# A change to a kernel

A Trainium2 kernel in Tile for eight cores. Each change is traced through the code before it is run; then its result is given, and at the end why.

## The inputs

From the reference program:

~~~python
D_MODEL = 1024
BATCH = 1
SEQ = 2048
DEPTH = 1
CHUNK = 64
HEAD_DIM = 64
CONV_GROUPS = 8
CONV_DIM = CONV_GROUPS * HEAD_DIM
RWKV_HEADS = 8
RWKV_DIM = RWKV_HEADS * HEAD_DIM
MIX_DIM = CONV_DIM + RWKV_DIM
CONV_K = 3
DECAY_RANK = 64
ICLR_RANK = 64
GATE_RANK = 160
D_FF = 2816
RWKV_COLS = 3 * RWKV_DIM + DECAY_RANK + ICLR_RANK + GATE_RANK
IN_COLS = 3 * CONV_DIM + RWKV_COLS
RMS_EPS = 1e-6
GN_EPS = HEAD_DIM * 1e-5
kernel_name = 'hybrid_shortconv_rwkv7_convffn_block'
_drawn_inputs = setup_float32
def setup_float32(seed: int = 0) -> dict:
    key = jax.random.key(0)
    ks = iter(jax.random.split(key, 32))
    nrm = lambda shape, s: jax.random.normal(next(ks), shape, jnp.float32) * s
    L = DEPTH
    return {
        'x': jax.random.normal(next(ks), (BATCH, SEQ, D_MODEL), jnp.float32),
        'pre_mix_g': 1.0 + nrm((L, D_MODEL), 0.02),
        'w_in': nrm((L, D_MODEL, IN_COLS), D_MODEL ** -0.5),
        'conv_a_w': nrm((L, CONV_K, CONV_DIM), 0.5),
        'shift_mu': jax.random.uniform(next(ks), (L, RWKV_COLS), jnp.float32),
        'w0': jax.random.uniform(next(ks), (L, RWKV_DIM), jnp.float32, -6.0, 0.0),
        'w2': nrm((L, DECAY_RANK, RWKV_DIM), 0.1),
        'a0': nrm((L, RWKV_DIM), 0.1),
        'a2': nrm((L, ICLR_RANK, RWKV_DIM), ICLR_RANK ** -0.5),
        'g2': nrm((L, GATE_RANK, RWKV_DIM), GATE_RANK ** -0.5),
        'k_k': 0.85 + nrm((L, RWKV_DIM), 0.02),
        'k_a': 1.0 + nrm((L, RWKV_DIM), 0.02),
        'r_k': nrm((L, RWKV_HEADS, HEAD_DIM), 0.1),
        'lnx_w': 1.0 + nrm((L, RWKV_DIM), 0.02),
        'lnx_b': nrm((L, RWKV_DIM), 0.01),
        'w_out': nrm((L, MIX_DIM, D_MODEL), MIX_DIM ** -0.5),
        'post_mix_g': 1.0 + nrm((L, D_MODEL), 0.02),
        'pre_ffn_g': 1.0 + nrm((L, D_MODEL), 0.02),
        'w_up': nrm((L, D_MODEL, 2 * D_FF), D_MODEL ** -0.5),
        'ffn_conv_w': nrm((L, CONV_K, 2 * D_FF), 0.5),
        'ffn_conv_b': nrm((L, 2 * D_FF), 0.01),
        'w_down': nrm((L, D_FF, D_MODEL), D_FF ** -0.5),
        'post_ffn_g': 1.0 + nrm((L, D_MODEL), 0.02),
    }
def setup_float32(seed=0):
    import zlib
    import numpy as np
    out = dict(_drawn_inputs(seed))
    spreads = {}
    factors = {'w2': 3.252,
     'a0': 3.448,
     'k_k': 15.791,
     'k_a': 5.65,
     'lnx_w': 6.178,
     'lnx_b': 29.639,
     'post_mix_g': 3.467,
     'pre_ffn_g': 3.44,
     'ffn_conv_b': 5.976,
     'post_ffn_g': 17.191}
    for name, (base, spread) in spreads.items():
        noise = np.random.default_rng([zlib.crc32(name.encode()), seed]).standard_normal(out[name].shape)
        drawn = base * np.exp(spread * noise) if base else spread * noise
        out[name] = __import__('jax').numpy.asarray(drawn.astype(out[name].dtype))
    for name, factor in factors.items():
        out[name] = (out[name] * factor).astype(out[name].dtype)
    return out
def setup_inputs():
    return {k: jnp.asarray(v).astype(jnp.bfloat16) for k, v in setup_float32(0).items()}
~~~

## The kernel

This version passes the check below. Parts that the changes do not touch are left out, as marked.

~~~python
import numpy as np
import ml_dtypes
import concourse.bass as bass
from concourse import mybir
from concourse.replica_groups import get_cc_xor_peer_info
BF = mybir.dt.bfloat16
F32 = mybir.dt.float32
ACT = mybir.ActivationFunctionType
ALU = mybir.AluOpType
NCORE = 8
TOK = 256
NIN = 260
NM = 258
LN2 = 0.6931471805599453
def input_shard_spec():
    return {}
C_ID, C_IST, C_CST, C_BON, C_MA, C_MR, C_MP, C_SC, C_ONE, C_END = (
    0, 128, 192, 256, 384, 448, 512, 576, 832, 960)
def _consts():
    c = np.zeros((128, C_END), np.float32)
    c[:, C_ID:C_ID + 128] = np.eye(128)
    i64 = np.eye(64)
# ... lines 23 to 34 left out
def _pidtab():
    tb = np.zeros((8, 128, 17), np.float32)
    for p in range(8):
        tb[p, :, 0] = float(p > 0)
        tb[p, :, 1 + p] = 1.0
        if p > 0:
            tb[p, :, 9 + p - 1] = 1.0
    return tb.reshape(8 * 128, 17)
def kernel(tc, ins, outs):
    nc = tc.nc
    out = outs[0]
    V, S, G, P = nc.vector, nc.scalar, nc.gpsimd, nc.tensor
    cst_d = nc.inline_tensor(_consts(), name="cst_tab")
    pid_d = nc.inline_tensor(_pidtab(), name="pid_tab")
    def mm(o, l, r, start=True, stop=True):
        return P.matmul(o, l, r, start=start, stop=stop, skip_group_check=True)
    def bc(ap, n):
        return ap.unsqueeze(2).to_broadcast(list(ap.shape) + [n])
# ... lines 53 to 55 left out
    wpool = es.enter_context(tc.sbuf_pool(name="wpool", bufs=8))
    mid = contextlib.ExitStack()
    psA = mid.enter_context(tc.psum_pool(name="psA", bufs=1))
    A = mid.enter_context(tc.sbuf_pool(name="A", bufs=1))
# ... lines 60 to 64 left out
    x_tm = [A0.tile([128, 1024], BF, name=f"x_tm{i}") for i in range(2)]
    x_h = A0.tile([4, 1024], BF, name="x_h")
    pm = pers.tile([128, 17], F32, name="pm")
    cst = pers.tile([128, C_END], BF, name="cst")
    par1 = pers.tile([128, 128], BF, name="par1")
    par = pers.tile([128, 128], BF, name="par")
# ... lines 71 to 84 left out
    w2p = pers.tile([128, 512], BF, name="w2p")
    a2p = pers.tile([128, 512], BF, name="a2p")
    g2a = pers.tile([128, 512], BF, name="g2a")
    g2b = pers.tile([32, 512], BF, name="g2b")
    V.memset(w2p[64:128, :], 0.0)
    V.memset(a2p[0:64, :], 0.0)
    def prow(eng, t, base, row, name, src, n):
        eng.dma_start(out=t[row:row + n, :], in_=src.rearrange("(n p) -> n p", p=128))
        off[name] = base + row
# ... lines 94 to 103 left out
    def wload(src, shape, pool=wpool, tag="w", bufs=8):
        t = pool.tile([128, 4096], BF, name="wslot", tag=tag, bufs=bufs)
        n = shape[0] * shape[1]
        v = t[:, 0:n].rearrange("p (a b) -> p a b", b=shape[1])
        nc.sync.dma_start(out=v, in_=src)
        return v
    w_in = ins["w_in"][0].rearrange("(k p) c -> p k c", p=128)
    WL = wload(w_in[:, :, 3072:3360], (8, 288))
    nc.sync.dma_start(out=w2p[0:64, :], in_=ins["w2"][0])
    nc.sync.dma_start(out=a2p[64:128, :], in_=ins["a2"][0])
    Wk = wload(w_in[:, :, 2048:2560], (8, 512))
    Wr = wload(w_in[:, :, 1536:2048], (8, 512))
    Wv = wload(w_in[:, :, 2560:3072], (8, 512))
    nc.sync.dma_start(out=g2a[:], in_=ins["g2"][0, 0:128, :])
    nc.sync.dma_start(out=g2b[:], in_=ins["g2"][0, 128:160, :])
    wgate = []
    def late(src):
        t = wpool.tile([128, 4096], BF, name="wslot", tag="w", bufs=8)
        v = t[:].rearrange("p (a b) -> p a b", b=512)
        wgate.append((v, src))
        return v
    WgB = late(w_in[:, :, 0:512])
    WhA = late(w_in[:, :, 1024:1536])
    WgC = late(w_in[:, :, 512:1024])
    w_o = ins["w_out"][0].rearrange("(k p) c -> p k c", p=128)
    WO = [late(w_o[:, :, i * 512:(i + 1) * 512]) for i in range(2)]
# ... lines 130 to 134 left out
    pf = pers.tile([128, 80], F32, name="pf")
    pd = pers.tile([128, 64], F32, name="pd")
    fc = pers.tile([128, 176], F32, name="fc")
    xT = pers.tile([128, 8, NM], BF, name="xT")
    yT = pers.tile([128, 8, NM], BF, name="yT")
    every = pers.tile([128, 8, 528], BF, name="every")
    mine = pers.tile([128, 528], BF, name="mine")
    ohI = pers.tile([128, 16, 64], BF, name="ohI")
    def PF(name, i):
        return pf[:, off[name] + i:off[name] + i + 1]
    def pm_tile(name="mmp"):
        return psA.tile([128, 512], F32, name=name, tag="ps", bufs=8)
    def pw_tile(name="wkp"):
        return psA.tile([128, 512], F32, name=name, tag="ps", bufs=8)
    xnT = A.tile([128, 8, NIN], BF, name="xnT")
    rkb = A.tile([128, 4, 128], BF, name="rkb")
    sqs = A0.tile([128, 1024], BF, name="sqs")
    xn = [A0.tile([128, 1024], BF, name=f"xn{i}") for i in range(2)]
    xm = A0.tile([4, 1024], BF, name="xm")
    eps_r = pers.tile([128, 1], F32, name="eps_r")
    V.memset(eps_r[:], 1e-6)
    def AF(*args, **kw):
        with tc.issue_after(first.ins):
            return S.activation(*args, **kw)
    pt = psA.tile([128, 32], BF, name="pt", tag="ps", bufs=8)
    P.transpose(pt[:], par1[0:32, :], ident[0:32, 0:32])
    V.tensor_copy(pf[:, 0:32], pt[:])
    mu0 = off["mu"]
    V.tensor_scalar(xm[:], x_h[:], pm[0:4, 0:1], None, ALU.mult)
    tph = psA.tile([128, 8, 4], BF, name="tph", tag="ps", bufs=8)
    for k in range(8):
        P.transpose(tph[:, k, :], xm[:, k * 128:(k + 1) * 128], ident[0:4, 0:4])
    xhT = A0.tile([128, 8, 4], F32, name="xhT")
    V.tensor_copy(xhT[:], tph[:])
    xhq = A0.tile([128, 8, 4], BF, name="xhq")
# ... lines 170 to 173 left out
    rh = A0.tile([128, 8], F32, name="rh")
    with tc.manual_schedule(engines={mybir.EngineType.Activation}):
        for i in range(2):
            s1 = A0.tile([128, 4], F32, name=f"s1_{i}")
            AF(sqs[:], x_tm[i][:], ACT.Square, scale=1.0 / 32, accum_out=s1[:, 0:1])
            AF(s1[:, 1:2], s1[:, 0:1], ACT.Ln, bias=eps_r[:])
            AF(s1[:, 2:3], s1[:, 1:2], ACT.Exp, scale=-0.5)
            V.tensor_scalar(xn[i][:], x_tm[i][:], s1[:, 2:3], None, ALU.mult)
        AF(rh[:, 0:4], psh[:, 0:4], ACT.Ln, scale=1.0 / 1024, bias=eps_r[:])
        rmsx = AF(rh[:, 4:8], rh[:, 0:4], ACT.Exp, scale=-0.5)
        tload = S.preload_act_table_set("sigmoid_and_others")
    V.tensor_copy(xT[:, :, 0:2], xhT[:, :, 2:4])
    V.tensor_tensor(xhT[:], xhT[:], bc(pf[:, 0:8], 4), ALU.mult)
    V.tensor_tensor(xnT[:, :, 0:4], xhT[:], rh[:, 4:8].unsqueeze(1).to_broadcast([128, 8, 4]), ALU.mult)
    V.tensor_scalar(pd[:, 0:15], pf[:, mu0:mu0 + 15], -1.0, 1.0, ALU.mult, ALU.add)
    def xT_part(i):
        for hf in range(2):
            tp = psA.tile([128, 4, 128], BF, name="tp", tag="ps", bufs=8)
            for k in range(4):
                kk_ = hf * 4 + k
                P.transpose(tp[:, k, :], x_tm[i][:, kk_ * 128:(kk_ + 1) * 128], ident)
            V.tensor_copy(xT[:, hf * 4:hf * 4 + 4, 2 + i * 128:130 + i * 128], tp[:])
    def xnT_part(i):
        for hf in range(2):
            tp = psA.tile([128, 4, 128], BF, name="tp", tag="ps", bufs=8)
            for k in range(4):
                kk_ = hf * 4 + k
                P.transpose(tp[:, k, :], xn[i][:, kk_ * 128:(kk_ + 1) * 128], ident)
            V.tensor_tensor(xnT[:, hf * 4:hf * 4 + 4, 4 + i * 128:132 + i * 128], tp[:],
                            bc(pf[:, hf * 4:hf * 4 + 4], 128), ALU.mult)
    xnT_part(0)
    xnT_part(1)
# ... lines 206 to 209 left out
    A1 = e1.enter_context(tc.sbuf_pool(name="A1", bufs=1, reuse_waits="tile"))
    def proj(w, c0, n):
        ps = pm_tile()
        for k in range(8):
            last = mm(ps[0:n, 0:NIN], w[:, k, c0:c0 + n], xnT[:, k, :], k == 0, k == 7)
        proj.last = last
        return ps
    def shifted(w, c0, n, mi, dst, dve=False):
        ps = proj(w, c0, n)
        t = A1.tile([128, NM], BF, name="sh", tag="sh", bufs=4)
        if dve:
            V.tensor_scalar(t[0:n, :], ps[0:n, 1:1 + NM], pf[0:n, mu0 + mi:mu0 + mi + 1], None, ALU.mult)
        else:
            S.activation(t[0:n, :], ps[0:n, 1:1 + NM], ACT.Copy, scale=pf[0:n, mu0 + mi:mu0 + mi + 1])
        V.scalar_tensor_tensor(dst, ps[0:n, 2:2 + NM], pd[0:n, mi:mi + 1], t[0:n, :], ALU.mult, ALU.add)
    tanhs = []
    def gate_act(fn, o, i_, **kw):
        with tc.issue_after(tload.ins):
            tanhs.append(S.activation(o, i_, fn, **kw))
    manual = contextlib.ExitStack()
    manual.enter_context(tc.manual_schedule(engines={mybir.EngineType.PE}))
    lo = A1.tile([128, NM], BF, name="lo")
    shifted(WL, 0, 128, 12, lo[:])
    gate_mm = proj.last
    gdq = [A1.tile([128, NM], BF, name="gdq0"), A1.tile([32, NM], BF, name="gdq1")]
    shifted(WL, 128, 128, 13, gdq[0][:])
# ... lines 236 to 238 left out
    sz = A1.tile([128, 4, TOK], F32, name="sz")
    sa = A1.tile([128, 4, NM], BF, name="sa")
    g = A.tile([128, 4, NM], BF, name="g")
    for i in range(4):
        ps = pw_tile()
        mm(ps[:, 0:NM], w2p[:, i * 128:(i + 1) * 128], lo[:])
        gate_act(ACT.Sigmoid, sz[:, i, :], ps[:, 2:NM], bias=PF("w0", i))
        ps = pw_tile()
        mm(ps[:, 0:NM], a2p[:, i * 128:(i + 1) * 128], lo[:])
        gate_act(ACT.Sigmoid, sa[:, i, :], ps[:, 0:NM], bias=PF("a0", i))
    for i in range(2):
        gate_act(ACT.Sigmoid, gdq[i][:], gdq[i][:])
    with contextlib.ExitStack() as st_:
        for t_ in tanhs:
            st_.enter_context(tc.issue_after(t_.ins))
        lnexp = S.preload_act_table_set("natural_log_exp_and_others")
    def AE(*args, **kw):
        with tc.issue_after(lnexp.ins):
            return S.activation(*args, **kw)
    kkb = A.tile([128, 4, 128], BF, name="kkb")
    def params2():
        pt = psA.tile([128, 48], BF, name="pt", tag="ps", bufs=8)
        P.transpose(pt[:], par[0:48, :], ident[0:48, 0:48])
        V.tensor_copy(pf[:, 32:80], pt[:])
        V.tensor_tensor(pd[:, 32:36], pf[:, off["kk"]:off["kk"] + 4], pf[:, off["kk"]:off["kk"] + 4], ALU.mult)
        V.tensor_scalar(pd[:, 28:32], pf[:, off["ka"]:off["ka"] + 4], -1.0, 1.0, ALU.mult, ALU.add)
        for i in range(4):
            V.tensor_scalar(kkb[:, i, :], bones, pd[:, 32 + i:33 + i], None, ALU.mult)
    def params3():
        for i in range(4):
            V.tensor_scalar(rkb[:, i, :], bones, PF("rk", i), None, ALU.mult)
    r = A.tile([128, 4, NM], BF, name="r")
    k = A1.tile([128, 4, NM], BF, name="k")
    v = A.tile([128, 4, NM], BF, name="v")
    bbg = A.tile([128, 4, NM], BF, name="bbg")
    gE = A.tile([128, 4, 4], F32, name="gE")
    Yl = A.tile([128, 4, NM], BF, name="Yl")
    Rt = A.tile([128, 4, NM], BF, name="Rt")
    bias_rn = A.tile([128, 1], F32, name="brn")
    V.memset(bias_rn[:], 16 * LN2)
    HP = [dict() for _ in range(4)]
    j4 = lambda ap: ap.rearrange("p (j t) -> p j t", t=64)
    HB = [slice(0, 64), slice(64, 128)]
    def mb(c0, n):
        return cst[:, c0:c0 + n].unsqueeze(1).to_broadcast([128, 4, n])
    def t1(name, dt=BF, n=TOK, bufs=2):
        return A1.tile([128, n], dt, name=name, tag=name, bufs=bufs)
    DEC = 0.60653065971263342
    def proj_k(i):
        shifted(Wk, i * 128, 128, 4 + i, k[:, i, :], i < 2)
    def scan(i):
        c = t1("c", F32)
        V.tensor_tensor_scan(c[:], cst[:, C_SC:C_SC + 256], sz[:, i, :], 0.0, ALU.mult, ALU.add)
        c3 = j4(c[:])
        E1 = A1.tile([128, 4, 65], BF, name=f"E1_{i}")
        G.memset(E1[:, :, 0:1], 1.0)
        E3 = t1("E3", bufs=4)
        AE(E3[:], c[:], ACT.Exp, scale=DEC)
        AE(E1[:, :, 1:65], c3, ACT.Exp, scale=-DEC)
        AE(gE[:, i, :], c3[:, :, 63], ACT.Exp, scale=-DEC)
        dI = A1.tile([128, TOK], BF, name=f"dI{i}")
        gEb = bc(gE[:, i, :], 64)
        G.tensor_tensor(j4(dI[:]), ist.unsqueeze(1).to_broadcast([128, 4, 64]), gEb, ALU.mult)
        HP[i].update(E1=E1, E3=E3, dI=dI, gEb=gEb)
    def ksquare(i):
        ksq = t1("ksq")
        G.tensor_tensor(ksq[:], k[:, i, 2:NM], k[:, i, 2:NM], ALU.mult)
        HP[i]["ksq"] = ksq
    def prep_k(i):
        d = HP[i]
        E1, E3, gEb = d["E1"], d["E3"], d["gEb"]
        ps = pw_tile()
        mm(ps[:, 0:TOK], kkb[:, i, :], d["ksq"][:])
        ln = t1("ln", F32)
        V.tensor_scalar(ln[:], ps[:, 0:TOK], 1e-24, None, ALU.max)
        AE(ln[:], ln[:], ACT.Ln, scale=float(2.0 ** 32))
        rn = t1("rn")
        AE(rn[:], ln[:], ACT.Exp, scale=-0.5, bias=bias_rn[:])
        kn = t1("kn")
        V.scalar_tensor_tensor(kn[:], k[:, i, 2:NM], PF("kk", i), rn[:], ALU.mult, ALU.mult)
        AR = A.tile([128, 4, 2, 64], BF, name=f"AR{i}")
        Bf, Kf, Bg, Kg, kna = t1("Bf", bufs=4), t1("Kf", bufs=4), t1("Bg", bufs=4), t1("Kg", bufs=4), t1("kna")
# ... lines 321 to 323 left out
        k4 = t1("k4", n=NM, bufs=4)
        V.tensor_scalar(k4[:], sa[:, i, :], PF("ka", i), pd[:, 28 + i:29 + i], ALU.mult, ALU.add)
        V.tensor_tensor(k4[:], k4[:], k[:, i, :], ALU.mult)
        V.tensor_tensor(Kf[:], k4[:, 2:NM], E3[:], ALU.mult)
# ... lines 328 to 330 left out
    def prep_r(i):
        d = HP[i]
        shifted(Wr, i * 128, 128, i, r[:, i, :])
        V.tensor_tensor(d["AR"][:, :, 1, :], j4(r[:, i, 2:NM]), d["E1"][:, :, 1:65], ALU.mult)
    def prep_v(i):
        shifted(Wv, i * 128, 128, 8 + i, v[:, i, :])
    def scores(i):
        d = HP[i]
        AR, Bf, Kf = d["AR"], d["Bf"], d["Kf"]
        QTB = A.tile([128, 4, 2, 64], BF, name=f"QTB{i}")
        MM_ = A.tile([128, 4, 2, 64], BF, name=f"MM{i}")
        PP = A1.tile([128, 4, 64], BF, name=f"PP{i}", bufs=2)
        QT = A1.tile([128, 4, 2, 64], BF, name=f"QT{i}", bufs=2)
# ... lines 344 to 354 left out
        V.tensor_tensor(PP[:], s3, mb(C_MP, 64), ALU.mult)
        V.tensor_tensor(QT[:, :, 1, :], QTB[:, :, 0, :], mb(C_IST, 64), ALU.add)
        for j in range(4):
            for b in HB:
# ... lines 359 to 363 left out
    def tokmaj(i):
        d = HP[i]
        AR, Bg, Kg, k4 = d["AR"], d["Bg"], d["Kg"], d["k4"]
        VB = A.tile([128, 2, 4, 64], BF, name=f"VB{i}")
        RX = A.tile([128, 3, 4, 64], BF, name=f"RX{i}")
# ... lines 369 to 384 left out
    def bonus_a(i):
        rk = t1("rkk", n=NM)
        G.tensor_tensor(rk[:], r[:, i, :], HP[i]["k4"][:], ALU.mult)
        HP[i]["rkk"] = rk
    def bonus_b(i):
        ps = pw_tile()
        mm(ps[:, 0:NM], rkb[:, i, :], HP[i]["rkk"][:])
        bb = t1("bb", n=NM)
        V.tensor_tensor(bb[:], ps[:, 0:NM], v[:, i, :], ALU.mult)
        V.tensor_scalar(bb[:], bb[:], PF("lb", i), None, ALU.add)
        G.tensor_tensor(bbg[:, i, :], bb[:], g[:, i, :], ALU.mult)
        G.tensor_scalar(g[:, i, :], g[:, i, :], PF("lw", i), None, ALU.mult)
    def mv(i):
        d = HP[i]
        pv = pw_tile()
        pv3 = pv[:, 0:256].rearrange("p (j c) -> p j c", c=64)
        for j in range(4):
            for b in HB:
                mm(pv3[b, j], d["MM"][b, j, 0, :], d["VB"][b, 0, j, :])
        S.copy(d["RX"][:, 0], pv3)
    def level(i, lev):
        d = HP[i]
        QT, PP = d["QT"], d["PP"]
# ... lines 408 to 412 left out
        if lev == 0:
            QTB = d["QTB"]
# ... lines 415 to 418 left out
            PPn = A1.tile([128, 4, 64], BF, name=f"PP{i}", bufs=2)
            V.tensor_copy(PPn[:], l23)
            S.copy(QT[:, :, 0, :], l13[:, :, 0, :])
            d["PP"] = PPn
            return
        for j in range(4):
            for b in HB:
                if lev < 4:
                    mm(l13[b, j], PP[b, j, :], QT[b, j], True, False)
                else:
                    mm(l13[b, j, 1, :], PP[b, j, :], QT[b, j, 1, :], True, False)
                mm(l13[b, j, 1, :], ist[b, :], QT[b, j, 1, :], False, True)
                if lev < 5:
                    mm(l23[b, j], QT[b, j, 0, :], PP[b, j, :])
        QTn = A1.tile([128, 4, 2, 64], BF, name=f"QT{i}", bufs=2)
        if lev < 4:
            S.copy(QTn[:].rearrange("p j q c -> p (j q c)"), l1[:])
        else:
            (S.copy if i % 2 == 0 else V.tensor_copy)(QTn[:, :, 1, :], l13[:, :, 1, :])
        if lev < 5:
            PPn = A1.tile([128, 4, 64], BF, name=f"PP{i}", bufs=2)
            (V.tensor_copy if lev < 4 or i % 2 == 0 else S.copy)(PPn[:], l23)
            d["PP"] = PPn
        d["QT"] = QTn
    def fin_x(i):
        d = HP[i]
        QT, RX = d["QT"], d["RX"]
        xp = pw_tile()
        xp4 = xp[:].rearrange("p (j q c) -> p j q c", j=4, c=64)
        XW = A.tile([128, 4, 2, 64], BF, name=f"XW{i}")
        for j in range(4):
            for b in HB:
                mm(xp4[b, j], QT[b, j, 1, :], RX[b, 0:2, j, :])
        S.copy(XW[:].rearrange("p j q c -> p (j q c)"), xp[:])
        d["XW"] = XW
    def fin_g(i):
        d = HP[i]
        XW, VB, AR, QTB = d["XW"], d["VB"], d["AR"], d["QTB"]
        gp = pw_tile()
        gp3 = gp[:].rearrange("p (q j c) -> p q j c", q=2, c=64)
        GT = A.tile([128, 4, 64], BF, name=f"GT{i}")
        Re = A.tile([128, 4, 64], BF, name=f"Re{i}")
# ... lines 461 to 467 left out
    fcr = [pers.tile([88, 128], BF, name=f"fcr{i}") for i in range(2)]
    fcw = ins["ffn_conv_w"][0].rearrange("k (n p) -> (k n) p", p=128)
    nc.sync.dma_start(out=fcr[0][:], in_=fcw[0:88, :])
    nc.sync.dma_start(out=fcr[1][0:44, :], in_=fcw[88:132, :])
    nc.sync.dma_start(out=fcr[1][44:88, :], in_=ins["ffn_conv_b"][0].rearrange("(n p) -> n p", p=128))
    gpb = pers.tile([128, 1024], BF, name="gpb")
    nc.sync.dma_start(out=gpb[:], in_=ins["post_ffn_g"][0:1, :].to_broadcast([128, 1024]))
    for v_, src in wgate:
        dma = nc.sync.dma_start(out=v_, in_=src)
        tc.add_manual_dep(dma.ins, gate_mm.ins.name, mybir.DependencyInfo(
            mybir.DependencyClass.Sync, mybir.DependencyReason.DATA), reason="conv weights behind the first projection")
    def gate(i):
        ps = pw_tile()
        mm(ps[:, 0:NM], g2a[:, i * 128:(i + 1) * 128], sgd[0][:], True, False)
        mm(ps[:, 0:NM], g2b[:, i * 128:(i + 1) * 128], sgd[1][:], False, True)
        S.copy(g[:, i, :], ps[:, 0:NM])
# ... lines 484 to 538 left out
    zer = A.tile([128, 512], BF, name="zer")
    V.memset(zer[:], 0.0)
    part = A.tile([128, 8, NM], BF, name="part")
    sqx = part
    for dt in range(8):
        G.tensor_tensor(sqx[:, dt, :], xT[:, dt, :], xT[:, dt, :], ALU.mult)
    cv = {}
    def conv_b(i):
        ps = proj(WgB, i * 128, 128)
        gB = A.tile([128, NIN], BF, name="gB", tag="gB", bufs=2)
        S.copy(gB[:], ps[:, 0:NIN])
        cv["gB"] = gB
    def conv_h(i):
        ps = proj(WhA, i * 128, 128)
        u = A.tile([128, NIN], BF, name="u", tag="u", bufs=2)
        V.tensor_tensor(u[:], ps[:, 0:NIN], cv["gB"][:], ALU.mult)
        t0 = A.tile([128, NM], BF, name="t0", tag="t0", bufs=1)
        t1_ = A.tile([128, NM], BF, name="t1", tag="t1", bufs=1)
        t2 = A.tile([128, NM], BF, name="t2", tag="t2", bufs=1)
        V.tensor_scalar(t0[:], u[:, 0:NM], PF("ca", i), None, ALU.mult)
        V.tensor_scalar(t1_[:], u[:, 1:1 + NM], PF("ca", 4 + i), None, ALU.mult)
        V.tensor_scalar(t2[:], u[:, 2:2 + NM], PF("ca", 8 + i), None, ALU.mult)
        V.tensor_tensor(t1_[:], t1_[:], t2[:], ALU.add)
        V.tensor_tensor(t0[:], t0[:], t1_[:], ALU.add)
        cv["t0"] = t0
    def conv_c(i):
        ps = proj(WgC, i * 128, 128)
        V.tensor_tensor(yT[:, i, :], ps[:, 2:2 + NM], cv["t0"][:], ALU.mult)
    def half_out(dt):
        ps = pm_tile()
        for e in range(4):
            mm(ps[:, 0:NM], WO[dt // 4][:, e, (dt % 4) * 128:(dt % 4 + 1) * 128], yT[:, e, :], e == 0, e == 3)
        S.copy(part[:, dt, :], ps[:, 0:NM])
    fillers = []
# ... lines 573 to 575 left out
    def fill(n):
        for _ in range(min(n, len(fillers))):
            f, i = fillers.pop(0)
            f(i)
# ... lines 580 to 591 left out
    for j in range(4):
        if j < 3:
            Sst[j] = [A.tile([128, 2, 128], BF, name=f"Sst{q}", bufs=3) for q in range(2)]
        prv = Sst.get(j - 1)
        for q in range(2):
            sp = pw_tile()
            sp3 = sp[:, 0:256].rearrange("p (i n) -> p i n", i=2)
            for e in range(2):
                i = 2 * q + e
                d = HP[i]
                for b in HB:
# ... lines 603 to 608 left out
                    elif j < 3:
                        mm(sp3[b, e, 64:128], d["GT"][b, j, :], prv[q][b, e, 64:128])
                    else:
                        mm(sp3[b, e, 64:128], prv[q][b, e, 64:128], d["GT"][b, j, :])
            cp = V.tensor_copy if q == 0 else S.copy
            if j < 3:
                cp(Sst[j][q][:], sp3)
            else:
                cp(mv_[:, 0, 2 * q:2 * q + 2], sp3[:, :, 64:128])
                cp(mv_[:, 1, 2 * q:2 * q + 2], sp3[:, :, 0:64])
        if j < 3:
            fill(1)
    def outputs(op3, j, c0):
        for i in range(4):
            d = HP[i]
            for b in HB:
                mm(op3[b, 0, i], d["XW"][b, j, 0, :], d["QTB"][b, j, 1, c0:], True, False)
                mm(op3[b, 0, i], d["VB"][b, 0, j, :], d["MM"][b, j, 1, c0:], False, j == 0)
                if j > 0:
                    mm(op3[b, 0, i], Sst[j - 1][i // 2][b, i % 2, 0:64], d["Re"][b, j, c0:], False, True)
                    mm(op3[b, 1, i], Sst[j - 1][i // 2][b, i % 2, 64:128], d["Re"][b, j, c0:])
    op = pw_tile()
    op3 = op[:, 0:16].rearrange("p (q i t) -> p q i t", q=2, t=2)
    outputs(op3, 3, 62)
    V.tensor_copy(mh[:, 1], op3[:, 0])
    V.tensor_copy(mh[:, 0], op3[:, 1])
    with tc.collective(replica_groups=[list(range(8))], shared_outs=[every[:]], sems=1) as cc:
        (recv,) = cc.sems
        inc = cc.remote_dma_broadcast_einops(every[:], mine[:], remote_sem=recv, repeat="R p f -> S p R f")
        cc.wait_inc(recv, inc, acquire=[every[:]])
    for j in range(4):
        op = pw_tile()
# ... lines 641 to 643 left out
        if j == 0:
            for i in range(4):
                G.tensor_copy(Rt[:, i, 2:66], HP[i]["Re"][:, 0, :])
        else:
            S.copy(Rt[:, :, 2 + j * 64:66 + j * 64], op3[:, 1])
    S0 = A.tile([128, NM], F32, name="S0")
    ps0 = pm_tile()
    for dt in range(8):
        mm(ps0[:, 0:NM], ones, sqx[:, dt, :], dt == 0, dt == 7)
    S.copy(S0[:], ps0[:, 0:NM])
    fill(len(fillers) - 9)
    for i in range(2):
        pt2 = psA.tile([128, 128], BF, name="pt2", tag="ps", bufs=8)
# ... lines 657 to 659 left out
    e2 = contextlib.ExitStack()
    A2 = e2.enter_context(tc.sbuf_pool(name="A2", bufs=1, reuse_waits="tile"))
    eps_gn = A2.tile([128, 1], F32, name="eps_gn")
    V.memset(eps_gn[:], 64e-5)
    hal = A2.tile([128, 16], F32, name="hal")
    hb = A2.tile([128, 16], BF, name="hb")
    hm = A2.tile([128, 8, 16], F32, name="hm")
# ... lines 667 to 670 left out
    def select(n, Sc):
        for q in range(2):
            for b in HB:
                mm(sel[b, 128 * q:128 * q + 128], ohI[b, 1 + n, :], Sc[q][b], False, False)
                if n < 6:
                    mm(sel[b, 256 + 128 * q:384 + 128 * q], ohI[b, 9 + n, :], Sc[q][b], False, False)
    for n in range(1, 7):
        Sx = [A2.tile([128, 2, 64], BF, name=f"Sx{q}", bufs=3) for q in range(2)]
        for q in range(2):
# ... lines 680 to 683 left out
            for e in range(2):
                for b in HB:
                    mm(p3[b, e], ev[b, n, 0, 2 * q + e, :], Sc[q][b, e, :], False, True)
            (V.tensor_copy if q == 0 else S.copy)(Sx[q][:], p3)
        select(n - 1, Sc)
        fill(1)
        Sc = [t[:] for t in Sx]
    V.tensor_tensor(hm[:], every[:, :, 512:528], bc(pm[:, 9:17], 16), ALU.mult)
    V.tensor_reduce(hal[:], hm[:].rearrange("p r c -> p c r"), mybir.AxisListType.X, ALU.add)
    V.tensor_copy(hb[:], hal[:])
    V.tensor_copy(Yl[:, :, 0:2], hb[:, 8:16].rearrange("p (i c) -> p i c", c=2))
    select(6, Sc)
    SS = A2.tile([128, 2, 4, 64], BF, name="SS")
# ... lines 697 to 700 left out
    for i in range(4):
        ps = pw_tile()
# ... lines 703 to 706 left out
        ysq = A2.tile([128, NM], BF, name="ysq", tag="ysq", bufs=4)
        S.activation(ysq[:], ps[:, 0:NM], ACT.Square)
        yc = A2.tile([128, NM], BF, name="yc", tag="yc", bufs=4)
        V.tensor_tensor(yc[:], ps[:, 0:NM], g[:, i, :], ALU.mult)
        ycs.append(yc)
        ysqs.append(ysq)
    fill(len(fillers))
    for i in range(4):
# ... lines 715 to 717 left out
        lnv = A2.tile([128, NM], F32, name="lnv", tag="lnv", bufs=4)
        AE(lnv[:], ps2[:, 0:NM], ACT.Ln, scale=1.0 / 64, bias=eps_gn[:])
        rs = A2.tile([128, NM], BF, name="rs", tag="rs", bufs=4)
        AE(rs[:], lnv[:], ACT.Exp, scale=-0.5)
        V.tensor_tensor(yc[:], yc[:], rs[:], ALU.mult)
        V.tensor_tensor(yT[:, 4 + i, :], yc[:], bbg[:, i, :], ALU.add)
    m_ = A2.tile([128, 8, NM], BF, name="m_")
    evf = every[:].rearrange("p r f -> p (r f)")
    h = evf[:, 0:8 * NM].rearrange("p (k c) -> p k c", c=NM)
    hn = evf[:, 8 * NM:16 * NM].rearrange("p (k c) -> p k c", c=NM)
    sums = [pw_tile(f"sum{e}") for e in range(3)]
    owp = {}
    def outp(dt, es_):
        if dt not in owp:
            owp[dt] = pm_tile()
            mm(owp[dt][:, 0:NM], ident, part[:, dt, :], True, False)
        for e in es_:
            mm(owp[dt][:, 0:NM], WO[dt // 4][:, 4 + e, (dt % 4) * 128:(dt % 4 + 1) * 128], yT[:, 4 + e, :], False, e == 3)
    sq_t = {}
    def evac(dt):
        ps = owp.pop(dt)
        sq1 = A2.tile([128, NM], BF, name="sq1", bufs=3)
        sq2 = A2.tile([128, NM], BF, name="sq2", bufs=3)
        xm_ = A2.tile([128, NM], BF, name="xmm", bufs=3)
        S.activation(sq1[:], ps[:, 0:NM], ACT.Square)
        V.tensor_scalar(m_[:, dt, :], ps[:, 0:NM], PF("post", dt), None, ALU.mult)
        S.activation(sq2[:], m_[:, dt, :], ACT.Square)
        V.tensor_tensor(xm_[:], m_[:, dt, :], xT[:, dt, :], ALU.mult)
        sq_t[dt] = (sq1, sq2, xm_)
    def sumup(dt):
        for e in range(3):
            mm(sums[e][:, 0:NM], ones, sq_t[dt][e][:], dt == 0, dt == 7)
    for e in range(3):
        outp(0, [e])
# ... lines 752 to 759 left out
        sumup(dt - 2)
    sumup(6)
    sumup(7)
    def rstd(src, name):
        lnm = A2.tile([128, NM], F32, name="lnm" + name)
        AE(lnm[:], src, ACT.Ln, scale=1.0 / 1024, bias=eps_r[:])
        rr = A2.tile([128, NM], BF, name="rr" + name)
        return rr, AE(rr[:], lnm[:], ACT.Exp, scale=-0.5)
    r1, _ = rstd(sums[0][:, 0:NM], "a")
    w_ = A2.tile([128, NM], F32, name="ssw")
    V.tensor_tensor(w_[:], sums[1][:, 0:NM], r1[:], ALU.mult)
    V.scalar_tensor_tensor(w_[:], sums[2][:, 0:NM], 2.0, w_[:], ALU.mult, ALU.add)
    V.tensor_tensor(w_[:], w_[:], r1[:], ALU.mult)
    V.tensor_tensor(w_[:], w_[:], S0[:], ALU.add)
    V.tensor_scalar(w_[:], w_[:], 0.0, None, ALU.max)
    r2, last = rstd(w_[:], "b")
    with tc.issue_after(last.ins):
        S.preload_act_table(ACT.Gelu_apprx_tanh)
    V.tensor_scalar(r2[:, 0:2], r2[:, 0:2], pm[:, 0:1], None, ALU.mult)
    hps = []
    for dt in range(8):
        E_ = G if dt >= 6 else V
        t = A2.tile([128, NM], BF, name="t", tag="t", bufs=3)
        E_.tensor_tensor(t[:], m_[:, dt, :], r1[:], ALU.mult)
        E_.tensor_tensor(h[:, dt, :], t[:], xT[:, dt, :], ALU.add)
        hp_ = A2.tile([128, NM], BF, name="hp", tag="hp", bufs=8)
        S.activation(hp_[:], h[:, dt, :], ACT.Copy, scale=PF("pref", dt))
        hps.append(hp_)
    for dt in range(8):
        V.tensor_tensor(hn[:, dt, :], hps[dt][:], r2[:], ALU.mult)
    e2.close()
    mid.close()
    w_up = ins["w_up"][0].rearrange("(k p) c -> p k c", p=128)
    w_dn = ins["w_down"][0].rearrange("(k p) c -> p k c", p=128)
    psB = es.enter_context(tc.psum_pool(name="psB", bufs=1, reuse_waits="tile"))
    B = es.enter_context(tc.sbuf_pool(name="B", bufs=1, reuse_waits="tile"))
    htm = B.tile([128, 2, 1024], BF, name="htm")
    gact = B.tile([128, 22, TOK], BF, name="gact")
    def conv(ps, fi):
        t0 = B.tile([128, TOK], F32, name="c0", tag="c0", bufs=4)
        S.activation(t0[:], ps[:, 2:NM], ACT.Identity, scale=fc[:, 88 + fi:89 + fi], bias=fc[:, 132 + fi:133 + fi])
        t1 = B.tile([128, TOK], F32, name="c1", tag="c1", bufs=4)
        V.scalar_tensor_tensor(t1[:], ps[:, 1:257], fc[:, 44 + fi:45 + fi], t0[:], ALU.mult, ALU.add)
        t2 = B.tile([128, TOK], BF, name="c2", tag="c2", bufs=6)
        V.scalar_tensor_tensor(t2[:], ps[:, 0:256], fc[:, fi:fi + 1], t1[:], ALU.mult, ALU.add)
        return t2
    WUg = {}
    WUu = {}
    DN = {}
    for q in range(6):
        n = 512 if q < 5 else 256
        WUg[q] = wload(w_up[:, :, q * 512:q * 512 + n], (8, n))
        WUu[q] = wload(w_up[:, :, 2816 + q * 512:2816 + q * 512 + n], (8, n))
    for q in range(6):
        n = 4 if q < 5 else 2
        DN[q] = wload(w_dn[:, q * 4:q * 4 + n, :], (n, 1024), B, f"dn{q}", 1)
    def upmm(w, c0):
        ps = psB.tile([128, 512], F32, name="up", tag="up", bufs=4)
        for kq in range(8):
            mm(ps[:, 0:NM], w[:, kq, c0:c0 + 128], hn[:, kq, :], kq == 0, kq == 7)
        return ps
    for fi in range(22):
        q, c0 = fi // 4, (fi % 4) * 128
        pg = upmm(WUg[q], c0)
        tg = conv(pg, fi)
        pu = upmm(WUu[q], c0)
        tu = conv(pu, 22 + fi)
        gl = B.tile([128, TOK], BF, name="gl", tag="gl", bufs=3)
        S.activation(gl[:], tg[:], ACT.Gelu_apprx_tanh)
        G.tensor_tensor(gact[:, fi, :], gl[:], tu[:], ALU.mult)
        if fi in (4, 6):
            i = (fi - 4) // 2
            tp = psB.tile([128, 8, 128], BF, name="tpb", tag="dn", bufs=2)
            for kq in range(8):
                P.transpose(tp[:, kq, :], h[:, kq, 2 + i * 128:130 + i * 128], ident)
            S.copy(htm[:, i, :].rearrange("p (k c) -> p k c", c=128), tp[:])
    negb = B.tile([128, 1], F32, name="negb")
    G.memset(negb[:], -0.5)
    fe = [wpool.tile([128, 4096], BF, name="fe", tag="w")[:].rearrange("p (r c) -> p r c", r=8) for _ in range(4)]
    for f_ in fe:
        V.memset(f_[:, 1:8, :], 0.0)
    oo = [B.tile([128, 512], BF, name=f"oo{q}") for q in range(4)]
    outv = out[0].rearrange("(r q p) c -> q p r c", q=2, p=128)
    with tc.collective(replica_groups=[list(range(8))], shared_outs=fe, sems=4) as cc:
        for i in range(2):
            pd_ = psB.tile([128, 1024], F32, name="dn", tag="dn", bufs=2)
            def down(hf, kq):
                mm(pd_[:, hf * 512:hf * 512 + 512], gact[:, kq, i * 128:(i + 1) * 128],
                   DN[kq // 4][:, kq % 4, hf * 512:hf * 512 + 512], kq == 0, kq == 21)
            if i == 0:
                for hf in range(2):
                    for kq in range(20):
                        down(hf, kq)
            for hf in range(2):
                for kq in range(20 if i == 0 else 0, 22):
                    down(hf, kq)
            junk = B.tile([128, 1024], BF, name="junk", tag="junk", bufs=2)
            sx = B.tile([128, 6], F32, name="sx", tag="sx", bufs=2)
            yg = B.tile([128, 1024], BF, name="yg", tag="yg", bufs=2)
            hs = [slice(0, 512), slice(512, 1024)]
            for hf in range(2):
                S.activation(junk[:, hs[hf]], pd_[:, hs[hf]], ACT.Square,
                             scale=1.0 / 32, accum_out=sx[:, hf:hf + 1])
                V.tensor_tensor(yg[:, hs[hf]], pd_[:, hs[hf]], gpb[:, hs[hf]], ALU.mult)
                if hf == 0:
                    V.tensor_scalar(sx[:, 3:4], sx[:, 0:1], 1e-6, None, ALU.add)
            V.tensor_tensor(sx[:, 2:3], sx[:, 1:2], sx[:, 3:4], ALU.add)
            G.tensor_tensor(sx[:, 4:5], sx[:, 2:3], negb[:], ALU.pow)
            V.scalar_tensor_tensor(oo[2 * i][:], yg[:, hs[0]], sx[:, 4:5], htm[:, i, hs[0]], ALU.mult, ALU.add)
            t = B.tile([128, 512], BF, name="ot", tag="ot", bufs=2)
            S.activation(t[:], yg[:, hs[1]], ACT.Copy, scale=sx[:, 4:5])
            V.tensor_tensor(oo[2 * i + 1][:], t[:], htm[:, i, hs[1]], ALU.add)
            for hf in range(2):
                q = 2 * i + hf
                for arm in tc.SwitchCoreId([mybir.EngineType.Pool], n=128):
                    r_ = arm.logical % 8
                    base = arm.logical - r_
                    if r_:
                        to = get_cc_xor_peer_info(arm.logical, r_)
                        cc.remote_dma(fe[q][:, r_, :], oo[q][:], remote_sem=cc.sems[q], pid=to.peer_pid,
                                      routing_id=to.peer_routing_id, dma_engine_mask=to.peer_dma_mask)
                    else:
                        total = sum(bin(get_cc_xor_peer_info(base + e, e).peer_dma_mask).count("1") for e in range(1, 8))
                        if q == 0:
                            cc.wait_entry_barrier(synchronizes=fe)
                        cc.wait_inc(cc.sems[q], total, acquire=[fe[q]])
    for q in range(4):
        i, cs = q // 2, slice((q % 2) * 512, (q % 2) * 512 + 512)
        nc.sync.dma_start(out=outv[i][:, 0, cs], in_=oo[q][:])
        nc.sync.dma_start(out=outv[i][:, 1:8, cs], in_=fe[q][:, 1:8, :])
    manual.close()
    es.close()
~~~

## The check

Each version is built for the chip and then run in the instruction-level simulator with its race detector on. The run must end, and the outputs must be finite and agree with the reference within bounds. A version can fail by a data race, a semaphore race, a deadlock, NaN or inf, wrong values, a read of memory that it has not written, or a refusal by the build. The simulator fills memory that was never written with NaN and refuses most reads of bytes that still belong to an earlier tile. Tile gives a tile its slot at its first write; tiles of one tag take their slots in the order in which the code first writes them, while other ready work may be reordered; a deadlock over slots is found when the kernel is built. The race detector takes semaphore waits and drains, with what follows from them, as order. Queue order serves between TensorE's matmuls and transposes, except in the row-tile case below; on another engine it does not order a compute instruction's write after an earlier compute instruction's read, whatever the distance. It also counts as data races, when nothing orders them, two engines on one PSUM bank and 32-partition quadrant, reads included; two matmuls from different row tiles of one tiling mode into one bank and quadrant; and two Pool instructions in which different Q7 cores both read or both write the same 16 partitions, the cores being counted from each operand's start partition. A wait on an engine's compute instruction covers its earlier compute instructions. Most reads of SBUF or PSUM bytes last written under another tensor's name are refused, padding included.

## Change 1, to the kernel above

~~~diff
--- before.py
+++ after.py
@@ -721,7 +721,20 @@
         AE(rs[:], lnv[:], ACT.Exp, scale=-0.5)
         V.tensor_tensor(yc[:], yc[:], rs[:], ALU.mult)
         V.tensor_tensor(yT[:, 4 + i, :], yc[:], bbg[:, i, :], ALU.add)
-    m_ = A2.tile([128, 8, NM], BF, name="m_")
+    m_ = wpool.tile([128, 4096], BF, name="m_", tag="w")[:, 0:8 * NM].rearrange("p (k c) -> p k c", c=NM)
+    w_up = ins["w_up"][0].rearrange("(k p) c -> p k c", p=128)
+    WUg = {}
+    WUu = {}
+    for q in range(6):
+        n = 512 if q < 5 else 256
+        WUg[q] = wload(w_up[:, :, q * 512:q * 512 + n], (8, n))
+        WUu[q] = wload(w_up[:, :, 2816 + q * 512:2816 + q * 512 + n], (8, n))
+    mp = A2.tile([128, 8, NM], BF, name="mp")
+    prefx = A2.tile([128, 8, NM], BF, name="prefx")
+    for dt in range(8):
+        V.tensor_scalar(prefx[:, dt, :], xT[:, dt, :], PF("pref", dt), None, ALU.mult)
+    r1, r2 = yT[:, 4, :], yT[:, 5, :]
+    us = [yT[:, i, :] for i in range(4)]
     evf = every[:].rearrange("p r f -> p (r f)")
     h = evf[:, 0:8 * NM].rearrange("p (k c) -> p k c", c=NM)
     hn = evf[:, 8 * NM:16 * NM].rearrange("p (k c) -> p k c", c=NM)
@@ -743,6 +756,7 @@
         V.tensor_scalar(m_[:, dt, :], ps[:, 0:NM], PF("post", dt), None, ALU.mult)
         S.activation(sq2[:], m_[:, dt, :], ACT.Square)
         V.tensor_tensor(xm_[:], m_[:, dt, :], xT[:, dt, :], ALU.mult)
+        V.tensor_scalar(mp[:, dt, :], m_[:, dt, :], PF("pref", dt), None, ALU.mult)
         sq_t[dt] = (sq1, sq2, xm_)
     def sumup(dt):
         for e in range(3):
@@ -760,36 +774,48 @@
         sumup(dt - 2)
     sumup(6)
     sumup(7)
-    def rstd(src, name):
+    def rstd(src, name, rr):
         lnm = A2.tile([128, NM], F32, name="lnm" + name)
         AE(lnm[:], src, ACT.Ln, scale=1.0 / 1024, bias=eps_r[:])
-        rr = A2.tile([128, NM], BF, name="rr" + name)
-        return rr, AE(rr[:], lnm[:], ACT.Exp, scale=-0.5)
-    r1, _ = rstd(sums[0][:, 0:NM], "a")
+        return AE(rr, lnm[:], ACT.Exp, scale=-0.5)
+    def upmm_(ps, w, c0, src, k):
+        mm(ps[:, 0:NM], w[:, k, c0:c0 + 128], src, k == 0, k == 7)
+    rstd(sums[0][:, 0:NM], "a", r1)
+    first4 = [pm_tile() for _ in range(4)]
     w_ = A2.tile([128, NM], F32, name="ssw")
-    V.tensor_tensor(w_[:], sums[1][:, 0:NM], r1[:], ALU.mult)
-    V.scalar_tensor_tensor(w_[:], sums[2][:, 0:NM], 2.0, w_[:], ALU.mult, ALU.add)
-    V.tensor_tensor(w_[:], w_[:], r1[:], ALU.mult)
+    hps = {}
+    def hpre(dt, E_):
+        t = A2.tile([128, NM], BF, name="t", tag="t", bufs=3)
+        E_.tensor_tensor(t[:], mp[:, dt, :], r1, ALU.mult)
+        hp_ = A2.tile([128, NM], BF, name="hp", tag="hp", bufs=8)
+        E_.tensor_tensor(hp_[:], t[:], prefx[:, dt, :], ALU.add)
+        hps[dt] = hp_
+    hpre(6, G)
+    hpre(7, G)
+    for dt in range(8):
+        if dt < 6:
+            hpre(dt, V)
+        if dt == 2:
+            V.tensor_tensor(w_[:], sums[1][:, 0:NM], r1, ALU.mult)
+        if dt == 4:
+            V.scalar_tensor_tensor(w_[:], sums[2][:, 0:NM], 2.0, w_[:], ALU.mult, ALU.add)
+        for e in range(4):
+            upmm_(first4[e], (WUg, WUu)[e % 2][0], (e // 2) * 128, hps[dt][:], dt)
+    V.tensor_tensor(w_[:], w_[:], r1, ALU.mult)
     V.tensor_tensor(w_[:], w_[:], S0[:], ALU.add)
     V.tensor_scalar(w_[:], w_[:], 0.0, None, ALU.max)
-    r2, last = rstd(w_[:], "b")
+    last = rstd(w_[:], "b", r2)
     with tc.issue_after(last.ins):
         S.preload_act_table(ACT.Gelu_apprx_tanh)
     V.tensor_scalar(r2[:, 0:2], r2[:, 0:2], pm[:, 0:1], None, ALU.mult)
-    hps = []
-    for dt in range(8):
-        E_ = G if dt >= 6 else V
-        t = A2.tile([128, NM], BF, name="t", tag="t", bufs=3)
-        E_.tensor_tensor(t[:], m_[:, dt, :], r1[:], ALU.mult)
-        E_.tensor_tensor(h[:, dt, :], t[:], xT[:, dt, :], ALU.add)
-        hp_ = A2.tile([128, NM], BF, name="hp", tag="hp", bufs=8)
-        S.activation(hp_[:], h[:, dt, :], ACT.Copy, scale=PF("pref", dt))
-        hps.append(hp_)
-    for dt in range(8):
-        V.tensor_tensor(hn[:, dt, :], hps[dt][:], r2[:], ALU.mult)
+    for dt in (6, 7):
+        G.tensor_tensor(hn[:, dt, :], hps[dt][:], r2, ALU.mult)
+    for dt in range(6):
+        V.tensor_tensor(hn[:, dt, :], hps[dt][:], r2, ALU.mult)
+    for e in range(4):
+        V.tensor_tensor(us[e], first4[e][:, 0:NM], r2, ALU.mult)
     e2.close()
     mid.close()
-    w_up = ins["w_up"][0].rearrange("(k p) c -> p k c", p=128)
     w_dn = ins["w_down"][0].rearrange("(k p) c -> p k c", p=128)
     psB = es.enter_context(tc.psum_pool(name="psB", bufs=1, reuse_waits="tile"))
     B = es.enter_context(tc.sbuf_pool(name="B", bufs=1, reuse_waits="tile"))
@@ -803,33 +829,31 @@
         t2 = B.tile([128, TOK], BF, name="c2", tag="c2", bufs=6)
         V.scalar_tensor_tensor(t2[:], ps[:, 0:256], fc[:, fi:fi + 1], t1[:], ALU.mult, ALU.add)
         return t2
-    WUg = {}
-    WUu = {}
     DN = {}
-    for q in range(6):
-        n = 512 if q < 5 else 256
-        WUg[q] = wload(w_up[:, :, q * 512:q * 512 + n], (8, n))
-        WUu[q] = wload(w_up[:, :, 2816 + q * 512:2816 + q * 512 + n], (8, n))
     for q in range(6):
         n = 4 if q < 5 else 2
         DN[q] = wload(w_dn[:, q * 4:q * 4 + n, :], (n, 1024), B, f"dn{q}", 1)
     def upmm(w, c0):
-        ps = psB.tile([128, 512], F32, name="up", tag="up", bufs=4)
+        ps = psB.tile([128, 512], F32, name="up", tag="up", bufs=8)
         for kq in range(8):
             mm(ps[:, 0:NM], w[:, kq, c0:c0 + 128], hn[:, kq, :], kq == 0, kq == 7)
         return ps
     for fi in range(22):
         q, c0 = fi // 4, (fi % 4) * 128
-        pg = upmm(WUg[q], c0)
+        pg = upmm(WUg[q], c0) if fi > 1 else us[2 * fi]
         tg = conv(pg, fi)
-        pu = upmm(WUu[q], c0)
+        pu = upmm(WUu[q], c0) if fi > 1 else us[2 * fi + 1]
         tu = conv(pu, 22 + fi)
         gl = B.tile([128, TOK], BF, name="gl", tag="gl", bufs=3)
         S.activation(gl[:], tg[:], ACT.Gelu_apprx_tanh)
         G.tensor_tensor(gact[:, fi, :], gl[:], tu[:], ALU.mult)
-        if fi in (4, 6):
-            i = (fi - 4) // 2
-            tp = psB.tile([128, 8, 128], BF, name="tpb", tag="dn", bufs=2)
+        if 2 <= fi < 10:
+            t = B.tile([128, NM], BF, name="hr", tag="hr", bufs=2)
+            G.tensor_tensor(t[:], m_[:, fi - 2, :], r1, ALU.mult)
+            G.tensor_tensor(h[:, fi - 2, :], t[:], xT[:, fi - 2, :], ALU.add)
+        if fi in (13, 15):
+            i = (fi - 13) // 2
+            tp = psB.tile([128, 8, 128], BF, name="tpb", tag="up", bufs=8)
             for kq in range(8):
                 P.transpose(tp[:, kq, :], h[:, kq, 2 + i * 128:130 + i * 128], ident)
             S.copy(htm[:, i, :].rearrange("p (k c) -> p k c", c=128), tp[:])
@@ -837,15 +861,15 @@
     G.memset(negb[:], -0.5)
     fe = [wpool.tile([128, 4096], BF, name="fe", tag="w")[:].rearrange("p (r c) -> p r c", r=8) for _ in range(4)]
     for f_ in fe:
-        V.memset(f_[:, 1:8, :], 0.0)
+        G.memset(f_[:, 1:8, :], 0.0)
     oo = [B.tile([128, 512], BF, name=f"oo{q}") for q in range(4)]
     outv = out[0].rearrange("(r q p) c -> q p r c", q=2, p=128)
+    hs = [slice(0, 512), slice(512, 1024)]
     with tc.collective(replica_groups=[list(range(8))], shared_outs=fe, sems=4) as cc:
         for i in range(2):
-            pd_ = psB.tile([128, 1024], F32, name="dn", tag="dn", bufs=2)
+            pd_ = [psB.tile([128, 512], F32, name="dn", tag="up", bufs=8) for _ in range(2)]
             def down(hf, kq):
-                mm(pd_[:, hf * 512:hf * 512 + 512], gact[:, kq, i * 128:(i + 1) * 128],
-                   DN[kq // 4][:, kq % 4, hf * 512:hf * 512 + 512], kq == 0, kq == 21)
+                mm(pd_[hf][:], gact[:, kq, i * 128:(i + 1) * 128], DN[kq // 4][:, kq % 4, hs[hf]], kq == 0, kq == 21)
             if i == 0:
                 for hf in range(2):
                     for kq in range(20):
@@ -853,39 +877,38 @@
             for hf in range(2):
                 for kq in range(20 if i == 0 else 0, 22):
                     down(hf, kq)
-            junk = B.tile([128, 1024], BF, name="junk", tag="junk", bufs=2)
+            junk = B.tile([128, 1024], BF, name="junk", tag="junk", bufs=1)
             sx = B.tile([128, 6], F32, name="sx", tag="sx", bufs=2)
             yg = B.tile([128, 1024], BF, name="yg", tag="yg", bufs=2)
-            hs = [slice(0, 512), slice(512, 1024)]
             for hf in range(2):
-                S.activation(junk[:, hs[hf]], pd_[:, hs[hf]], ACT.Square,
-                             scale=1.0 / 32, accum_out=sx[:, hf:hf + 1])
-                V.tensor_tensor(yg[:, hs[hf]], pd_[:, hs[hf]], gpb[:, hs[hf]], ALU.mult)
+                S.activation(junk[:, hs[hf]], pd_[hf][:], ACT.Square, scale=1.0 / 32, accum_out=sx[:, hf:hf + 1])
                 if hf == 0:
+                    V.tensor_tensor(yg[:, hs[hf]], pd_[hf][:], gpb[:, hs[hf]], ALU.mult)
                     V.tensor_scalar(sx[:, 3:4], sx[:, 0:1], 1e-6, None, ALU.add)
             V.tensor_tensor(sx[:, 2:3], sx[:, 1:2], sx[:, 3:4], ALU.add)
             G.tensor_tensor(sx[:, 4:5], sx[:, 2:3], negb[:], ALU.pow)
+            V.tensor_tensor(yg[:, hs[1]], pd_[1][:], gpb[:, hs[1]], ALU.mult)
             V.scalar_tensor_tensor(oo[2 * i][:], yg[:, hs[0]], sx[:, 4:5], htm[:, i, hs[0]], ALU.mult, ALU.add)
             t = B.tile([128, 512], BF, name="ot", tag="ot", bufs=2)
             S.activation(t[:], yg[:, hs[1]], ACT.Copy, scale=sx[:, 4:5])
             V.tensor_tensor(oo[2 * i + 1][:], t[:], htm[:, i, hs[1]], ALU.add)
-            for hf in range(2):
-                q = 2 * i + hf
-                for arm in tc.SwitchCoreId([mybir.EngineType.Pool], n=128):
-                    r_ = arm.logical % 8
-                    base = arm.logical - r_
-                    if r_:
-                        to = get_cc_xor_peer_info(arm.logical, r_)
+            for arm in tc.SwitchCoreId([mybir.EngineType.Pool, mybir.EngineType.SP], n=128):
+                r_ = arm.logical % 8
+                base = arm.logical - r_
+                if r_:
+                    to = get_cc_xor_peer_info(arm.logical, r_)
+                    for q in (2 * i, 2 * i + 1):
                         cc.remote_dma(fe[q][:, r_, :], oo[q][:], remote_sem=cc.sems[q], pid=to.peer_pid,
                                       routing_id=to.peer_routing_id, dma_engine_mask=to.peer_dma_mask)
-                    else:
-                        total = sum(bin(get_cc_xor_peer_info(base + e, e).peer_dma_mask).count("1") for e in range(1, 8))
-                        if q == 0:
-                            cc.wait_entry_barrier(synchronizes=fe)
+                else:
+                    total = sum(bin(get_cc_xor_peer_info(base + e, e).peer_dma_mask).count("1") for e in range(1, 8))
+                    if i == 0:
+                        cc.wait_entry_barrier(synchronizes=fe)
+                    for q in (2 * i, 2 * i + 1):
                         cc.wait_inc(cc.sems[q], total, acquire=[fe[q]])
-    for q in range(4):
-        i, cs = q // 2, slice((q % 2) * 512, (q % 2) * 512 + 512)
-        nc.sync.dma_start(out=outv[i][:, 0, cs], in_=oo[q][:])
-        nc.sync.dma_start(out=outv[i][:, 1:8, cs], in_=fe[q][:, 1:8, :])
+                    for q in (2 * i, 2 * i + 1):
+                        nc.sync.dma_start(out=outv[i][:, 0, hs[q % 2]], in_=oo[q][:])
+                    for q in (2 * i, 2 * i + 1):
+                        nc.sync.dma_start(out=outv[i][:, 1:8, hs[q % 2]], in_=fe[q][:, 1:8, :])
     manual.close()
     es.close()
~~~

### Trace

1. The diff in order.
 - Hunk 1: `m_` moves from pool A2 to `wpool`, tag "w" (8 slots of 8192 B). The twelve `wload` calls for `WUg`/`WUu` move ahead of the output projection. `mp` and `prefx` are new in A2. `r1`, `r2` and `us` become rows 4, 5 and 0 to 3 of `yT`.
 - Hunk 2: `evac` also writes `mp[:, dt, :]`.
 - Hunk 3: `rstd` writes a given row. `first4` takes four PSUM tiles of tag "ps" and accumulates the first four up-projections on unscaled `hp`. `hn` is scaled by `r2` on two engines, and `us` receives the scaled `first4`.
 - Hunk 4: the old weight loads go, psB tag "up" has 8 bufs, fi 0 and 1 read `us`, `h` is formed on Pool at fi 2 to 9, and the transposes move to fi 13 and 15 under tag "up".
 - Hunk 5: memsets of `fe` go to Pool, and the down tiles split in two under tag "up".
 - Hunk 6: the sends, waits and output DMAs are grouped per i in a Pool and SP switch.

2. Tag "w", first writes by hand. The early ones are DMAs: `WL`, `Wk`, `Wr`, `Wv` in `wload`, then in the `for v_, src in wgate` loop `WgB`, `WhA`, `WgC`, `WO[0]`, `WO[1]`. That is nine tiles in 8 slots, so the ninth takes the slot of a released one, `WL` at the earliest. In the printed code the projection weights have their last readers in the projections and the fillers. `WO` is read to the end by `outp`: `WO[dt // 4][:, 4 + e, ...]`.

3. The next first writes in code order. `m_ = wpool.tile(...)[:, 0:8 * NM].rearrange(...)` only makes a view. The lines after it call `wload`, and each call issues `nc.sync.dma_start(out=v, in_=src)` at once. The first write of `m_` is `V.tensor_scalar(m_[:, dt, :], ps[:, 0:NM], PF("post", dt), ...)` in `evac`, and `evac` is defined further down. So the order of first writes is WUg0, WUu0, WUg1, WUu1, WUg2, WUu2, WUg3, WUu3, WUg4, WUu4, WUg5, WUu5, then `m_`, then four `fe`. The position of the `tile()` call before the loads changes nothing, since a slot is given at the first write.

4. Can all twelve loads find slots before `m_` needs one? Once the six projection weights other than `WO` are released, six slots are free: WUg0, WUu0, WUg1, WUu1, WUg2, WUu2 fill them. `WUg[3]` must wait for a `WO` half, and `WUu[3]` for the other. Even if both halves were released, the eight slots then hold WUg0 to WUu3, and `WUg[4]` must wait for one of those eight tiles to lose its last reader.

5. When is the first of those readers done? `WUg[0]` is read by `upmm_(first4[e], (WUg, WUu)[e % 2][0], ...)` and again at fi 2 and 3 by `upmm(WUg[q], c0)` with q = 0, since only `fi > 1` takes that path. These matmuls read `hn[:, kq, :]`. `hn` is written from `hps[dt]` and `r2`. `r2` comes from `w_`, `w_` from `sums[1]` and `sums[2]`, and these from `sq2` and `xm_`, both read from `m_`. `r1` needs `sums[0]`, made of `sq1` tiles that are filled in the same `evac`. The other seven tiles are read still later, at fi 2 to 15, also through `hn`.

6. The loop is therefore: `m_` gets a slot only after `WUu[5]` has got one, because it is first written later in the tag. `WUg[4]`, `WUu[4]`, `WUg[5]` and `WUu[5]` get slots only after `WUg[0]` and its neighbours are released. They are released only after matmuls that need `hn`. `hn` needs `m_`. Could the scheduler let the ready `m_` write go ahead of the blocked DMAs? Other ready work may be reordered, but tiles of one tag keep their code order, so the slot cannot be given to `m_` first.

7. A second path tests the same thing at `WUg[3]`. It needs `WO[0]` released, that is `outp(3, ...)` done. Tag "ps" has 8 slots, three held by `sums`, so a few `outp` tiles may be filled without `evac`; but `WO[1]` needs `outp(7)`. Eight `owp` tiles beside three sums exceed 8 banks, so `outp(7)` needs some `evac`, which writes `m_`. The calls between are partly left out, but this path is not needed for step 6.

8. Was the ordering harmless before? The former `m_` was in A2 with its own slot, and the `WU` loads stood after the whole mixing part. WUg4 then waited on fi 3, which waited on nothing later in the tag. The hazard arises only from putting `m_` behind the loads in tag "w".

9. The rest, briefly.
 - `yT` rows: `r1` overwrites row 4 after `outp` matmuls have read it, by way of `sums[0]`, which takes every `evac`. `us` overwrites rows 0 to 3, read by `half_out`, run as fillers before `fill(len(fillers))` ends. Tile's tracking orders these. `yT` is in `pers`, so it survives `e2.close()`.
 - `mp` and `prefx` are written under their own names before `hpre` reads them.
 - PSUM: `first4` at 4 plus `sums` at 3 is 7 of 8 banks, each accumulation group in its own bank, so no `start` clears another group's bits.
 - Factoring `r2` out of the up-projection is exact per token column, since `r2` varies only along the free dimension; its first two columns are multiplied by `pm` before use in `us` and `hn`.
 - In psB, `tpb` is 8 × 128 × 2 = 2048 B, one bank; eight "up" slots fill the 8 banks.
 - Pool operands `mp`, `prefx`, `r1`, `hps`, `m_`, `xT` and `h` are all in SBUF, as the Trainium skill's PSUM page requires of GpSimd.
 - A2 loses `m_` (4128 B) and two 516 B rows and gains 8256 B; the total cannot be formed here.

10. Sends: Pool and SP both enter the switch, and `oo` is complete before each send by data dependence. How `wait_inc` maps to engines is the builder's behaviour and is not judged. None of it runs before the cycle of step 6.

11. Weighing: the slot cycle is on every schedule and depends only on printed lines: twelve loads precede the first write of `m_` in an eight-slot tag, and the release of any of the first eight needs `m_`. It is met when the kernel is built, ahead of any race or value fault. The forecast is a deadlock over the slots of tag "w".

Verdict before the run: it deadlocks (chance of passing: 4 in 100).

### Result

The version deadlocked.

~~~text
concourse.bass_interp.DeadlockException: Deadlock detected!
Tile wslot_2639 (needed by I-2640, InstDMACopy from kernel.py::108) is waiting for a slot of tag 'w' of pool 'wpool' (bufs=8); all of that tag's slots are held by wslot_160, wslot_161, wslot_2627, wslot_2629, wslot_2631, wslot_2633, wslot_2635, wslot_2637.
If the tiles on a line above must be live at the same time, raise bufs= for their tag or give some of them another tag.
Core 0, ins I-2642, InstDMACopy from kernel.py::108 deadlocked waiting for instruction I-2640, InstDMACopy from kernel.py::108 to start in instruction I-2642
Core 0, ins I-2644, InstDMACopy from kernel.py::108 deadlocked waiting for instruction I-2642, InstDMACopy from kernel.py::108 to start in instruction I-2644
Core 0, ins I-2679, InstTensorScalarPtr from kernel.py::756 deadlocked waiting for instruction I-2650, InstDMACopy from kernel.py::108 to start in instruction I-2679
Core 0, ins I-2680, InstActivation from kernel.py::757 deadlocked waiting for instruction I-2679, InstTensorScalarPtr from kernel.py::756 to complete in instruction I-2680
Core 0, ins I-2681, InstTensorTensor from kernel.py::758 deadlocked waiting for instruction I-2679, InstTensorScalarPtr from kernel.py::756 to complete in instruction I-2681
Core 0, ins I-2682, InstTensorScalarPtr from kernel.py::759 deadlocked waiting for instruction I-2679, InstTensorScalarPtr from kernel.py::756 to complete in instruction I-2682
Core 0, ins I-2688, InstTensorScalarPtr from kernel.py::756 deadlocked 
~~~

## Trying a fix

Steps 3 to 6 found it: wslot_2639, seventh of the loads at line 108, lacks a slot of tag 'w', and `m_` (I-2679, line 756) waits for load I-2650 to start. The repair must first-write `m_` ahead of the loads; a small memset does so and keeps the prefetch.

~~~diff
--- before.py
+++ after.py
@@ -723,4 +723,5 @@
         V.tensor_tensor(yT[:, 4 + i, :], yc[:], bbg[:, i, :], ALU.add)
     m_ = wpool.tile([128, 4096], BF, name="m_", tag="w")[:, 0:8 * NM].rearrange("p (k c) -> p k c", c=NM)
+    V.memset(m_[:, 0, 0:2], 0.0)
     w_up = ins["w_up"][0].rearrange("(k p) c -> p k c", p=128)
     WUg = {}
~~~

`m_` and five loads fill the six free slots, and two more follow the `WO` halves. The remaining five loads follow the releases at fi 3, 7 and 9, and the four `fe` those at fi 11 and 15, so no wait leads back. `evac` overwrites the memset. Hidden risks remain: the size of A2, rounding through `mp` and `us`, and the output DMAs, which now stand only in the arm of core 0. They weigh less than the closed cycle. Chance of passing: 70 in 100.

The patched version passed the check.

The run confirms that a first write of `m_` ahead of the loads ends the deadlock, and that the risks named in the forecast did not fail the check; the patched version was not run on a chip. The patch cures the fault for the check. Its memset is an extra write, and `m_` holds a slot early, so `WUu[2]` waits for a `WO` half. "Steps 3 to 6 found it" leaves out that the build stopped on step 7's path. "The repair must" is too strict: a place for `m_` outside tag "w", as before the change, would open the cycle too.

## Why change 1 failed

Tiles of one tag get their slots at their first writes, in code order, as the check states. A load ahead of `m_` must therefore never wait for a release that needs `m_`. The build met this first at the `WO` halves: `WO[0]` is freed only after the matmuls of `outp(3)`, and `WO[1]` only after those of `outp(7)`. TensorE runs here in the order written (`tc.manual_schedule(engines={mybir.EngineType.PE})`), and a `sumup` that stands before such an `outp` waits for tiles which `evac` makes along with `m_`. The lines that call `outp` and `evac` are partly left out, so this part about `WO` is likely only; that `m_` waits for the last load, I-2650, is in the message. Freeing `WO` would not have been enough, since the loads that hold the other six slots are read together with `hn`, which is made from `m_`.

Before the change `m_` had its own place in A2, and the loads stood behind the whole mixing part. A load that waited for `WO` or for an earlier weight then held up nothing that this release needed.

On a chip. The build stops while the instructions are being ordered, so no program exists and nothing reaches a chip.

The trace in hindsight. The forecast was right, and step 3 decided it. The message stops sooner than step 6's loop, at `WUg[3]`, with both `WO` tiles still held, so `WUg[4]` is never the first to wait. Step 7's "this path is not needed for step 6" holds, since step 6's loop closes even with `WO` free, but it sets aside the wait that the build met first. Step 7's "three held by `sums`" is false before the first `sumup`, since `sums` too get their slots at their first writes; its count of banks does not explain why `WO[0]` was still held. Step 5 is loose as well: the `upmm_` matmuls read `hps`, which need `m_` through `mp` and `r1`, and `WUu[0]` is read at the same places as `WUg[0]`, not later. Neither opens the loop. Step 4's "six projection weights other than `WO`" is loose: seven used that tag, one of them having given its slot to the ninth tile; its six free slots, eight less two for `WO`, are right. The result settles step 6's question whether `m_` could be given a slot ahead of the blocked loads: it could not. The failing version never ran, so steps 9 and 10 were untested there; the patched version, which leaves those lines as they were, passed the check.

To carry over. When a tile moves into a tag shared with weight prefetches, list that tag's first writes, not its `tile()` calls, and check that no load ahead of a tile waits for a slot whose release needs that tile.
